# A change to a kernel

A Trainium2 kernel in raw Bass. Each change is traced through the code before it is run; then its result is given, and at the end why.

## The inputs

From the reference program:

~~~python
D_MODEL = 1024
BATCH = 1
SEQ = 512
DEPTH = 2
HEAD_DIM = 64
PLE_DIM = 256
GRID_W = 64
ROPE_THETA = 10000.0
RMS_EPS = 1e-6
D_FF = 2816
A_HEADS = 12
A_KV_HEADS = 4
A_GROUP = A_HEADS // A_KV_HEADS
A_RADIUS = 128
B_PAIRS = ((128, 1), (512, 4), (2048, 16))
B_SLOTS = 4
B_HEADS = B_SLOTS * len(B_PAIRS)
C_HEADS = D_MODEL // HEAD_DIM
NA_KH = 8
NA_KW = 16
A_Q = A_HEADS * HEAD_DIM
A_KV = A_KV_HEADS * HEAD_DIM
B_W = B_HEADS * HEAD_DIM
AB_IN = A_Q + 2 * A_KV + 3 * B_W
AB_OUT = A_Q + B_SLOTS * HEAD_DIM
C_IN = 3 * C_HEADS * HEAD_DIM
C_OUT = C_HEADS * HEAD_DIM
N_EVEN = (DEPTH + 1) // 2
N_ODD = DEPTH // 2
NEG_INF = -1e30
DEPTH_2 = 1
EPS = 1e-6
D_MIX = D_MODEL
HG_HEADS = 4
HG_DK = 128
HG_DV = 128
HG_WIDTH = HG_HEADS * HG_DV
HG_CHUNK = 64
NSA_HEADS = 8
NSA_KV_GROUPS = 2
NSA_HD = 64
NSA_WIDTH = NSA_HEADS * NSA_HD
NSA_KV = NSA_KV_GROUPS * NSA_HD
CMP_BLOCK = 32
CMP_STRIDE = 16
CMP_HIDDEN = 256
SEL_BLOCK = 64
N_SEL = 16
WINDOW = 512
Q_BLOCK = 128
TOP_K = 8
def setup_inputs(seed=0):
    out = dict(first_inputs(seed))
    for name, value in second_inputs(seed + 1).items():
        if name != "x":
            out[name + "_2"] = value
    return out
def setup_inputs(seed=0):
    import zlib
    import numpy as np
    out = dict(_drawn_inputs(seed))
    spreads = {}
    factors = {'sink_a': 56.32,
     'norm1_g_2': 2.969,
     'hg_norm_g_2': 16.467,
     'cmp_pos_k_2': 8.0,
     'cmp_b1_k_2': 60.97,
     'cmp_pos_v_2': 14.085,
     'cmp_b1_v_2': 64.0,
     'final_g_2': 7.93,
     'norm2_g_2': 4.7,
     'router_bias_2': 3.366}
    for name, (base, spread) in spreads.items():
        noise = np.random.default_rng([zlib.crc32(name.encode()), seed]).standard_normal(out[name].shape)
        drawn = base * np.exp(spread * noise) if base else spread * noise
        out[name] = __import__('jax').numpy.asarray(drawn.astype(out[name].dtype))
    for name, factor in factors.items():
        out[name] = (out[name] * factor).astype(out[name].dtype)
    return out
~~~

## The kernel

This version passes the check below. Parts that the changes do not touch are left out, as marked.

~~~python
from contextlib import ExitStack, contextmanager
import numpy as np
import concourse.bass as bass
from concourse import mybir
ALU = mybir.AluOpType
ACT = mybir.ActivationFunctionType
AX = mybir.AxisListType
F32 = mybir.dt.float32
F32R = mybir.dt.float32r
I32 = mybir.dt.int32
BF16 = mybir.dt.bfloat16
P = 128
# ... lines 13 to 71 left out
PART_AT = {n: KD * k for k, n in enumerate(PARTS)}
# ... lines 73 to 97 left out
def block_kernel(nc, dr, out, stop_at=None):
    with ExitStack() as ctx:
# ... lines 100 to 133 left out
        ps_t = ctx.enter_context(nc.psum_tensor("ps", [P, 8 * T], F32))
# ... lines 135 to 141 left out
        ps = tiles(ps_t[:, :], T)
# ... lines 143 to 212 left out
        def plan_ab():
# ... lines 214 to 217 left out
            for p in range(6):
                for t in range(TT):
                    lo, hi = max(t - 1, 0), min(t + 2, TT)
                    n, a, b = (hi - lo) * P, (lo - t + 1) * P, 2 * (len(units) % 2)
                    units.append(dict(
# ... lines 223 to 228 left out
                        pair=p, t=t))
            for p in range(2):
                for t in range(TT):
                    tk = slice(t * P, t * P + P)
                    c0 = [[256 + (4 * g + 2 * p + hf) * HD for g in range(3)] for hf in range(2)]
                    units.append(dict(
# ... lines 235 to 242 left out
                        pair=6 + p, t=t))
            return units
        C_LO = [0, 64, 192, 256]
        def plan_c():
# ... lines 247 to 249 left out
            for p in range(8):
                for t in range(TT):
                    lo, b = C_LO[t], 2 * (len(units) % 2)
                    slot = len(units) // 2 % 3
                    units.append(dict(
# ... lines 255 to 261 left out
                        pair=p, t=t))
# ... lines 263 to 274 left out
        def plan_n():
# ... lines 276 to 280 left out
            for p in range(4):
                for t in range(TT):
                    n, tk = (t + 1) * P, slice(t * P, t * P + P)
                    units.append(dict(
                        mms=[(2 * g + hf, n, qr[rows[hf], p, tk], kk[rows[hf], g, 0:n]) for g in range(2) for hf in range(2)],
                        mask=mask[:, N_MASK + 384 - t * P:N_MASK + 512], n=n, pair=p, t=t, first=t == 0, last=t == TT - 1,
# ... lines 287 to 292 left out
        fo = {n: sem(f"fo_{n}") for n in ("sc_ready", "sc_read", "exps", "pt_ready", "pts_act", "pts_dve", "pv", "out", "rden", "rden_wide")}
        at = pairs = 0
# ... lines 295 to 299 left out
        for name, units in (("ab", plan_ab()), ("c", plan_c())):
            step = 1 if name == "ab" else 2
            for j in range(len(units) + step):
                if j < len(units):
# ... lines 304 to 306 left out
                    un["pieces"] = [(*piece("dve" if (j % 2 == 1 if n == 4 else k == 1) else "act"), 4 * k, min(4 * k + 4, n))
                                    for k in range((n + 3) // 4)]
                if j >= step and units[j - step]["last"]:
                    units[j - step]["spread"] = piece("act")
            FOLDED[name] = dict(units=units, at=at, pairs=pairs, qkv=sem(f"{name}_qkv"))
            at += len(units)
            pairs += units[-1]["pair"] + 1
        att = {n: sem(f"att_{n}") for n in ("mask_in", "qkv", "sc_ready", "sc_read", "exps", "probs", "pt_ready", "pts", "pv", "out",
                                            "c_ready", "c_less", "c_exp", "c_probs")}
        n_units, C_AT, turns_n = plan_n(), 3, 0
        for j, un in enumerate(n_units):
            un["pieces"] = list(range(turns_n, turns_n + un["t"] + 1))
# ... lines 319 to 323 left out
        spread_at = [un["spread"][0] for f in FOLDED.values() for un in f["units"] if un["last"]]
# ... lines 325 to 345 left out
        hg = {n: sem(f"hg_{n}") for n in ("mask_in", "row", "lbe", "decay", "qk", "mul", "rect", "x_near", "x_far", "x_sb", "pv",
                                          "o_sq", "o_sum", "o_std", "o_gain", "o_out", "q", "k")}
        cm = {n: sem(f"cm_{n}") for n in ("blk", "step")}
        rt = {n: sem(f"rt_{n}") for n in ("lg_sig",)}
        moe = {n: sem(f"moe_{n}") for n in ("sil_hid", "dn_in")}
        tab = {n: sem(f"tab_{n}") for n in (
# ... lines 352 to 356 left out
            "pairs",
# ... lines 358 to 404 left out
        before, iota_t = mask[:, 0:P], mask[:, P:P + T]
# ... lines 406 to 449 left out
        def each_unit(eng, phase, part, work=None, lead=None, beside=0, hook=None):
            n = BASE[phase][1]
            step = 6 if phase.startswith("down") else 2
# ... lines 453 to 456 left out
            def turn(i, last):
                for j in range(step):
                    if lead is not None and isinstance(i, int) and j == 1:
                        lead()
                    if not last or j + 2 < step:
                        part(phase, i, step, j + 2, floats((j + 2) % step))
                    if work is not None:
                        work(i, j)
            turns = n // step if ahead else n // step - 1
# ... lines 466 to 485 left out
            if not ahead:
                turn(n // step - 1, True)
        @block.sync
        def _(sp):
# ... lines 490 to 538 left out
            for st in STAGES:
# ... lines 540 to 556 left out
                elif st == "mix_1":
# ... lines 558 to 574 left out
                    for n in range(3, 16):
                        sp.wait_ge(fo["sc_read"], 2 * (FOLDED["c"]["at"] + 2 * (n - 2)))
# ... lines 577 to 682 left out
        def _(pe):
# ... lines 684 to 694 left out
            def keep_clock(bank, n, add=False):
                z = zeros[:, :].bitcast(BF16)
                for _ in range(n):
                    nc.tensor.matmul(ps[:, bank, 0:2 * P], z[:, 0:P], z[:, 0:2 * P], start=not add, stop=not add)
# ... lines 699 to 754 left out
            def dense(phase, operand):
                wh, wl = ([tiles(w[s], P) for s in range(2)] for w in (w_hi, w_lo))
                at = PART_AT[operand]
                def product(s, w, x, k, start=False, stop=False):
                    return nc.tensor.matmul(ps[:, s, :], w[s][:, k, :], x[:, k, :], start=start, stop=stop)
                def upper_x(s, k):
                    pe.wait_ge(x_hi_ready, at + k + 1)
                    product(s, wh, x_hi, k, start=(k == 0))
                    product(s, wl, x_hi, k)
                def lower_x(s, k):
                    pe.wait_ge(x_ready, at + k + 1)
# ... lines 766 to 825 left out
                if operand == "ffn1_0":
                    spread_factor(operand)
                    keep_clock(4, 26)
# ... lines 829 to 893 left out
                            last = three(ps[:, 2 + m, :], wh[:, f - f0, :], wl[:, f - f0, :], hid_hi[:, f, :], hid_lo[:, f, :],
                                         f == 0, f == NF - 1)
                        last.then_inc(units_done, 1)
            def folded(name):
                a = FOLDED[name]
                units, at, evacuated = a["units"], a["at"], {"act": fo["pts_act"], "dve": fo["pts_dve"]}
                v = f"v_{name}"
                pe.wait_ge(evac_done, u(v) + 2 + CHUNKS[v][-1]["first"])
                keep_clock(4 * (len(CHUNKS[v]) % 2 == 0), 12 if name == "ab" else 24)
                pe.wait_ge(a["qkv"], 1)
                def bank_free(k):
                    if k >= 2:
                        eng, n = owner[k - 2]
                        pe.wait_ge(evacuated[eng], n)
                def scores(i):
                    un = units[i]
                    if i > un["before"]:
                        pe.wait_ge(fo["sc_read"], 2 * (at + i - un["before"]))
                    for b, c, n, q, kk in un["mms"]:
                        last = nc.tensor.matmul(ps[:, b, c:c + n], q, kk, start=True, stop=True)
                    last.then_inc(fo["sc_ready"], 1)
                def turn(j):
                    un = units[j]
                    pe.wait_ge(fo["exps"], 2 * (at + j + 1))
                    for k, _, _, c0, c1 in un["pieces"]:
                        bank_free(k)
                        for c in range(c0, c1):
                            hf, at_s, _ = un["chunks"][c]
                            last = nc.tensor.transpose(ps[:, 4 + k % 2, (c - c0) * P:(c - c0) * P + P],
                                                       scores_of(name, j, hf)[:, at_s:at_s + P], eye[:, :])
                        last.then_inc(fo["pt_ready"], 1)
                def values(j):
                    un = units[j]
                    n = a["pairs"] + un["pair"]
                    for _, eng, m, _, _ in un["pieces"]:
                        pe.wait_ge(evacuated[eng], m)
                    if un["first"] and n >= 2:
                        pe.wait_ge(fo["out"], n - 1)
                    if j in (1, len(units) // 2 + 1) and name == "c":
                        pe.wait_ge(v_shifted[j // (len(units) // 2)], 32)
                    nk = len(un["chunks"])
                    for c, (hf, _, v) in enumerate(un["chunks"]):
# ... lines 936 to 943 stand in the diff
                            last = nc.tensor.transpose(ps[:, 4 + k % 2, t * P:t * P + P], rden_wide[n % 2][:, t * P:t * P + P], eye[:, :])
                        last.then_inc(fo["pt_ready"], 1)
                step = 1 if name == "ab" else 2
                late = 3 if name == "ab" else 4
                for i in range(0, len(units) + late, step):
                    if i < len(units):
                        for j in range(i, i + step):
                            scores(j)
                    if i == 0 and name == "ab":
                        keep_clock(7, 12)
                    if 2 <= i <= len(units) + 1:
# ... lines 955 to 962 stand in the diff
                if hd == 0:
                    pe.wait_ge(hg["x_sb"], 2)
                else:
                    pe.wait_ge(hg["o_std"], hd)
                if hd == 2:
                    pe.wait_ge(att["qkv"], 1)
                for t in range(TT):
                    last = nc.tensor.matmul(hg_sum[hd][:, t:t + 1], sq[:, hd % 2, t * P:t * P + P], ones[:, 0:1], start=True, stop=True)
                last.then_inc(hg["o_sum"], 1)
            def head_rows(hd):
                pe.wait_ge(factor, FACTOR_AT[f"head{hd}"] + 1)
                if hd in (1, 2):
                    pe.wait_ge(hg["o_out"], hd)
                token_rows(7 if hd == 3 else 6, hg_inv[hd]).then_inc(factor, 1)
            def gated():
                units = n_units
                pe.wait_ge(att["qkv"], 1)
                pe.wait_ge(hg["x_sb"], 8)
                def turn(k, srcs):
                    if k >= 2:
                        pe.wait_ge(att["pts"], k - 1)
                    for c, src in enumerate(srcs):
                        last = nc.tensor.transpose(ps[:, 4 + k % 2, c * P:c * P + P], src, eye[:, :])
                    last.then_inc(att["pt_ready"], 1)
                for i in range(len(units) + 3):
                    if i < len(units):
                        for k, (b, n, q, kk) in enumerate(units[i]["mms"]):
                            if i > 0:
                                pe.wait_ge(att["sc_read"], 4 * i + k - 3)
                            nc.tensor.matmul(ps[:, b, 0:n], q, kk, start=True, stop=True).then_inc(att["sc_ready"], 1)
                    if i == 0:
                        head_sum(3)
                        head_rows(2)
                    if i == 1:
                        pe.wait_ge(hg["o_std"], 4)
                        pe.wait_ge(hg["o_out"], 3)
                        for un in units:
                            for hf, q, kk, c in un["cmp"]:
                                last = nc.tensor.matmul(ps[:, 6 + hf, c:c + 32], q, kk, start=True, stop=True)
                        last.then_inc(att["c_ready"], 1)
                    if i == 2:
                        pe.wait_ge(att["c_less"], 1)
                        head_rows(3)
# ... lines 1006 to 1014 stand in the diff
                        if j == C_AT:
                            pe.wait_ge(att["c_probs"], 1)
                            for hf in range(2):
                                turn(c_pieces[hf], [c_p[:, T * hf + p * P:T * hf + p * P + P] for p in range(4)])
                    if i >= 3:
                        j = i - 3
                        un = units[j]
                        pe.wait_ge(att["pts"], un["pieces"][-1] + 1)
                        if un["first"] and un["pair"] >= 2:
                            pe.wait_ge(att["out"], un["pair"] - 1)
                        elif un["first"]:
                            pe.wait_ge(*((att["c_less"], 1) if un["pair"] == 0 else (hg["o_out"], 4)))
                        if un["last"] and un["pair"] == 0:
                            pe.wait_ge(att["pts"], c_pieces[-1] + 1)
                        b = 6 + un["pair"] % 2
                        for c, (hf, _, v) in enumerate(un["chunks"]):
                            last = nc.tensor.matmul(ps[64 * hf:64 * hf + 64, b, un["t"] * P:un["t"] * P + P], v,
                                                    n_pt[j % 2][:, c * P:c * P + P], start=(un["first"] and c < 2), stop=False)
                        if un["last"]:
                            for t in range(TT):
                                for hf in range(2):
                                    a = T * hf + un["pair"] * P
                                    last = nc.tensor.matmul(ps[64 * hf:64 * hf + 64, b, t * P:t * P + P], vcmp[:, 2 * t + hf, :],
                                                            c_pt[:, a:a + P], start=False, stop=(t == TT - 1))
                        last.then_inc(att["pv"], 1)
            def hgrn():
                q, v = tiles(big[:, R_HQ:R_HF], T), tiles(big[:, R_VI:R_VSW], T)
                def bank_waits(i):
                    if i == 0:
                        pe.wait_ge(evac_done, u("tok_2") + 2 + CHUNKS["tok_2"][0]["units"])
                    elif i == 16:
                        pe.wait_ge(evac_done, u("tok_2") + 2 + 8)
                    elif i % 16 >= 2:
                        r, hd = hg_step(i - 2)
                        if r < 5:
                            pe.wait_ge(hg["mul"], 10 * (hd // 2) + 2 * r + hd % 2 + 1)
                        else:
                            pe.wait_ge(hg["rect"], 6 * (hd // 2) + 2 * (r - 5) + hd % 2 + 1)
                def scores(i):
                    r, hd = hg_step(i)
                    bank_waits(i)
# ... lines 1056 to 1064 left out
                        else:
                            half = 1 << (r - 1)
                            for a in range(0, P, 2 * half):
                                ks, qs = (slice(t * P + a + d, t * P + a + d + half) for d in (0, half))
                                last = nc.tensor.matmul(o[a:a + half, qs], hg_kw[:, hd, ks], hg_qw[:, hd, qs], start=True, stop=True)
                    last.then_inc(hg["qk"], 1)
                def near(hd):
                    pe.wait_ge(hg["q"], hg_at(7, hd))
                    pe.wait_ge(hg["k"], hg_at(7, hd))
                    if hd == 0:
                        pe.wait_ge(evac_done, u("tok_2") + 2 + 8)
                    elif hd == 2:
                        pe.wait_ge(hg["o_std"], 2)
                    for n, a in enumerate((0, 2)):
                        c = 256 * (hd % 2) + n * P
                        last = nc.tensor.matmul(ps[:, 3, c:c + P], hg_kw[:, hd, a * P:a * P + P], hg_qw[:, hd, a * P + P:a * P + 2 * P],
                                                start=True, stop=True)
                    last.then_inc(hg["x_near"], 1)
                def far(hd):
                    pe.wait_ge(hg["q"], hg_at(8, hd))
                    pe.wait_ge(hg["k"], hg_at(8, hd))
                    if hd == 3:
                        pe.wait_ge(hg["rect"], 11)
                    elif hd >= 1:
                        pe.wait_ge(hg["x_sb"], hd + 2)
                    for a in range(2):
                        last = nc.tensor.matmul(ps[:, 0 if hd == 3 else 2, 256 * a:256 * a + 256], hg_kw[:, hd, a * P:a * P + P],
                                                hg_qw[:, hd, 256:512], start=True, stop=True)
                    last.then_inc(hg["x_far"], 1)
                def values(hd):
                    pe.wait_ge(hg["mul"], 10 * (hd // 2) + 8 + hd % 2 + 1)
                    pe.wait_ge(hg["rect"], 6 * (hd // 2) + 4 + hd % 2 + 1)
                    if hd >= 2:
                        pe.wait_ge(hg["o_out"], hd - 1)
                    for b in range(TT):
                        nc.tensor.matmul(ps[:, 4 + hd % 2, b * P:b * P + P], v[:, b, hd * P:hd * P + P], hg_scores[hd][:, b, :],
                                         start=(b == 0), stop=False)
                def far_values(hd):
                    pe.wait_ge(hg["x_sb"], 4 * (hd // 2) + 3 + hd % 2)
                    for a, (c, w) in enumerate(((0, 384), (384, 256), (640, 128))):
                        last = nc.tensor.matmul(ps[:, 4 + hd % 2, T - w:T], v[:, a, hd * P:hd * P + P], hg_far[hd % 2][:, c:c + w],
# ... lines 1106 to 1111 stand in the diff
                        compress_step(2 * i + 1)
                    elif i == 16:
                        near(0)
                    elif i == 17:
                        near(1)
                    elif i == 18:
                        values(0)
                    elif i == 19:
                        far(0)
                    elif i == 20:
                        values(1)
                    elif i == 21:
                        far_values(0)
                    elif i == 22:
                        far(1)
                    elif i == 23:
                        head_sum(0)
                    elif i == 24:
                        far_values(1)
                    elif i == 25:
                        head_rows(0)
                    elif i == 26:
                        head_sum(1)
                    elif i == 27:
# ... lines 1136 to 1141 stand in the diff
                far(2)
                values(3)
                far(3)
                far_values(2)
                far_values(3)
                head_sum(2)
            def compress_step(n):
                U, kv, q, l = u("cmp"), n // 16, n // 4 % 4, n % 4
                if n == 0:
                    pe.wait_ge(evac_done, u("tok_2") + 2 + CHUNKS["tok_2"][0]["units"])
                if n % 16 == 0:
                    pe.wait_ge(cm["blk"], kv + 1)
                if l == 0:
                    pe.wait_ge(loaded[q % 2], 16 * ((U + 4 * kv + q) // 2 + 1))
                w = tiles(tiles(stage[q % 2], 256)[:, l, :], P)
                for j in range(2):
                    c = (2 * kv + j) * 62
                    last = nc.tensor.matmul(ps[:, 7, c:c + 62], w[:, j, :], cm_blk[kv][4 * q + l],
                                            start=(n % 16 == 0 and j == 0), stop=(n % 16 == 15 and j == 1))
                if l == 3:
                    last.then_inc(units_done, 1)
            def compressed_heads():
                pe.wait_ge(cm["step"], 3)
                for kv in range(2):
                    w2 = tiles(col("w2k" if kv == 0 else "w2v"), HD)
                    hb = cm_x[:, kv * 124:kv * 124 + 124].rearrange("p (j n) -> p j n", j=2)
                    for g in range(2):
                        for j in range(2):
                            if kv == 0:
                                last = nc.tensor.matmul(ps[64 * g:64 * g + 64, 7, 256:256 + N_CMP], w2[:, j, :], hb[:, j, g * 31:g * 31 + 31],
                                                        start=(j == 0), stop=(j == 1))
                                continue
                            for r in range(0, P, 32):
                                last = nc.tensor.matmul(ps[r:r + N_CMP, 7, 320 + g * HD:320 + g * HD + HD],
                                                        hb[:, j, g * 31:g * 31 + 31], w2[:, j, :],
                                                        start=(j == 0), stop=(j == 1))
                last.then_inc(cm["step"], 1)
            def router():
                for k in range(KD):
                    pe.wait_ge(x_hi_ready, PART_AT["norm2"] + k + 1)
                    r = slice(N_EXP * (k % 2), N_EXP * (k % 2 + 1))
# ... lines 1183 to 1237 left out
            def fill_table(t):
                pe.wait_ge(tab["pairs"], t + 1)
# ... lines 1240 to 1271 left out
            def routed():
                more_n = pe.value_load(n_more[0:1, 0:1], min_val=MIN_BLOCKS // 2 - 2, max_val=MAX_BLOCKS // 2 - 2)
                pe.sem_inc(bk["dn"], 1)
                pe.sem_inc(bk["oev"], 2)
                gate_up(0, 0, range(1))
                turn_tokens(1, 1, 16)
                gate_up(0, 0, range(1, 2))
                turn_hidden(0, 0)
                def down(s, i, last=False):
                    pe.wait_ge(bk["hts"], i * 2 + (s + 1))
                    pe.wait_ge(raw_parted[2], i * 2 + (s + 1))
                    pe.wait_ge(bk["oev"], i * 2 + (s + 1))
                    wh, wl = (tiles(last_hi, D), tiles(last_lo, D)) if last else (tiles(raw_hi[2], D), tiles(raw_lo[2], D))
                    for n in range(2):
                        for j in range(2):
                            c = slice(n * T, (n + 1) * T)
                            done = three(ps[:, 4 + 2 * s + n, :], hid_t_hi[s][:, j, :], hid_t_lo[s][:, j, :],
                                         wh[:, j, c], wl[:, j, c], j == 0, j == 1)
                    done.then_inc(bk["dn"], 1)
                with pe.Fori(0, more_n + 1) as i:
                    for s in range(2):
                        turn_tokens(s, i * 2 + (s + 2), i * 16 + 32)
                        gate_up(1 - s, i * 2 + (s + 1))
                        down(s, i)
                        turn_hidden(1 - s, i * 2 + (s + 1))
                gate_up(1, more_n * 2 + 3)
                down(0, more_n + 1)
                turn_hidden(1, more_n * 2 + 3)
                pe.wait_ge(bk["xt"], more_n * 2 + 4)
                pe.wait_ge(moe["dn_in"], 32)
                shared_down(0, True)
                down(1, more_n + 1, last=True)
                def add(t, k):
                    for c in range(2):
                        done = nc.tensor.matmul(ps[:, 2 * t + c, :], eye_w[4 * t + PE_ROWS.index(k)], row[t, k][:, c * T:(c + 1) * T],
                                                start=(k == 2 and t > 0), stop=(k == 7))
                    return done
                pe.wait_ge(row_in[2], 64)
                for t in range(TT):
                    if t % 2 == 0:
                        pe.wait_ge(tab["scaled"], t // 2 + 1)
                    if t >= 2:
                        pe.wait_ge(bk["oev"], more_n * 2 + (3 + t))
# ... lines 1315 to 1320 stand in the diff
                    pe.wait_ge(row_in[t], 64 + 32)
                    for k in LATE:
                        last = add(t, k)
                    last.then_inc(fin["mm"], 1)
            def expert_gu(U, j, ks=range(KD)):
                s = j % 2
                pe.wait_ge(loaded[s], 16 * ((U + j) // 2 + 1))
                w = tiles(stage[s], P)
                for k in ks:
                    last = nc.tensor.matmul(ps[:, j if j < 2 else j + 2, :], w[:, k, :], xn[:, k, :], start=(k == 0), stop=(k == KD - 1))
                if k == KD - 1:
                    last.then_inc(units_done, 1)
            for st in STAGES:
                if st.startswith("ffn"):
                    ffn(st)
                elif st.startswith("ple"):
                    l = st[-1]
                    dense(f"pg_{l}", st)
                    pe.wait_ge(p_step, int(l) * 7 + 1)
                    U = u(f"pp_{l}")
                    pe.wait_ge(evac_done, U + 2)
                    for s in range(2):
                        pe.wait_ge(parted, CUT[f"pp_{l}"] + s + 1)
                        wh, wl = tiles(w_hi[s], T), tiles(w_lo[s], T)
                        for m in range(4):
                            for k in range(2):
                                c, t = slice(m * P, m * P + P), slice(k * T, k * T + T)
                                last = three(ps[:, 4 * s + m, :], wh[:, k, c], wl[:, k, c], p_hi[:, t], p_lo[:, t],
                                             k == 0, k == 1)
                            last.then_inc(units_done if m == 3 else p_step, 1)
                elif st == "mix_0":
                    pe.wait_ge(consts_in, 48)
                    dense("in_ab", st)
                    spread_rstd(st, 0)
                    token_major("v_ab")
                    folded("ab")
                    dense("out_ab", "out_ab")
                elif st == "mix_1":
                    dense("in_c", st)
                    spread_rstd(st, 0)
                    token_major("v_c")
                    folded("c")
                    dense("out_c", "out_c")
# ... lines 1364 to 1369 stand in the diff
                    token_major("tok_2")
                    hgrn()
                    gated()
                    spread_factor("first")
                    dense("out_2", "out_2")
                elif st == "moe":
                    token_major_h()
                    rows_of_gains()
                    router()
                    token_major_tokens()
                    U = u("shared")
                    pe.wait_ge(evac_done, U + 2)
                    pe.wait_ge(tab["tok_sb"], 2 + TT - 1)
                    expert_gu(U, 0, range(4))
                    ranks()
                    expert_gu(U, 0, range(4, KD))
                    turn_blocks()
                    expert_gu(U, 1)
                    fill_table(0)
                    pe.wait_ge(tab["tok_sb"], 2 + TT)
                    expert_gu(U, 2, range(4))
                    fill_table(1)
                    fill_table(2)
                    fill_table(3)
                    expert_gu(U, 2, range(4, KD))
                    expert_gu(U, 3, range(6))
                    pe.wait_ge(moe["sil_hid"], 1)
                    turn_tokens(0, None, 16)
                    expert_gu(U, 3, range(6, KD))
                    routed()
        @block.scalar
        def _(act):
            link = Chain(act, act_own)
            act.dma_start(cols[:, 0:FIRST], dr["cols"][:, 0:FIRST]).then_inc(cols_in, 16)
            act.wait_ge(set_up, 1)
            def upper(phase, turn, step, j, n=UNIT):
                U = BASE[phase][0] + j
                s = U % 2
                act.wait_ge(loaded[s], turn * (8 * step) + 16 * (U // 2 + 1))
                if U >= 2:
                    act.wait_ge(units_done, turn * step + (U - 1))
# ... lines 1411 to 1491 left out
            def folded(name):
                a = FOLDED[name]
                units, at = a["units"], a["at"]
                for i in range(len(units) + 4):
                    if i >= 4 and units[i - 4]["last"]:
                        n = a["pairs"] + units[i - 4]["pair"]
                        k = units[i - 4]["spread"][0]
                        act.wait_ge(fo["pt_ready"], k + 1)
                        if n > 0:
                            act.wait_ge(fo["out"], n)
                        nc.scalar.activation(r_sb, ps[:, 4 + k % 2, :], ACT.Copy).then_inc(fo["pts_act"], 1)
                    if 2 <= i <= len(units) + 1:
                        j = i - 2
                        for k, eng, _, c0, c1 in units[j]["pieces"]:
                            if eng == "act":
                                act.wait_ge(fo["pt_ready"], k + 1)
                                if j >= PT_SLOTS[name]:
                                    act.wait_ge(fo["pv"], at + j + 1 - PT_SLOTS[name])
                                nc.scalar.activation(turned_of(name, j)[:, c0 * P:c1 * P], ps[:, 4 + k % 2, 0:(c1 - c0) * P], ACT.Copy
                                                     ).then_inc(fo["pts_act"], 1)
                    if i < len(units):
                        un = units[i]
                        n = a["pairs"] + un["pair"]
                        negm, den = negm_p[un["pair"] % 2], den_p[un["pair"] % 2]
                        for hf in range(2):
                            k = 4 * hf + un["t"]
                            act.wait_ge(fo["sc_read"], 2 * (at + i) + hf + 1)
                            if hf == 0 and un["first"] and n >= 2:
                                act.wait_ge(fo["rden"], n - 1)
                            width = sum(m[2] for m in un["masks"][hf])
                            p = scores_of(name, i, hf)[:, 0:width]
                            nc.scalar.activation(p, p, ACT.Exp, scale=-1.0, bias=negm[:, k:k + 1], accum_out=den[:, k:k + 1]
                                                 ).then_inc(fo["exps"], 1)
                        if un["last"] and un["sinks"] is not None:
                            if un["pair"] > 0:
                                act.wait_ge(fo["rden"], n)
# ... lines 1528 to 1532 left out
            def gated():
# ... lines 1534 to 1537 left out
                for i in range(len(units) + 2):
                    if i >= 2:
                        j = i - 2
                        if j >= 2:
                            act.wait_ge(att["pv"], j - 1)
                        for m, k in enumerate(units[j]["pieces"]):
# ... lines 1544 to 1547 left out
                    if i < len(units):
# ... lines 1549 to 1551 left out
                        for g in range(2):
                            for hf in range(2):
                                k = 2 * g + hf
                                act.wait_ge(att["sc_read"], 4 * i + k + 1)
# ... lines 1556 to 1571 left out
            def sigmoids():
# ... lines 1573 to 1575 left out
                act.wait_ge(cm["step"], 1)
                nc.scalar.activation(cm_t, cm_t, ACT.Sigmoid, scale=GELU_C).then_inc(cm["step"], 1)
            def hgrn():
# ... lines 1579 to 1588 left out
                def near(hd):
                    act.wait_ge(hg["x_near"], 2 * (hd // 2) + 2)
                    if hd >= 2:
                        act.wait_ge(hg["pv"], hd - 1)
# ... lines 1593 to 1597 left out
                def squares(hd):
                    act.wait_ge(hg["pv"], hd + 1)
# ... lines 1600 to 1632 left out
            for st in STAGES:
# ... lines 1634 to 1667 left out
                elif st == "mix_0":
# ... lines 1669 to 1673 left out
                    for k in range(KD):
                        operand(k, fo["out"], k + 1)
                    weights("out_ab", lead=lambda: second_operand("0") if stop_at != st else None)
                elif st == "mix_1":
# ... lines 1678 to 1681 left out
                    for k in range(KD):
                        operand(k, fo["out"], FOLDED["c"]["pairs"] + k + 1)
# ... lines 1684 to 1805 left out
        def _(pool):
# ... lines 1807 to 1811 left out
            def lower(phase, turn, step, j, n=UNIT):
                s = j % 2
                pool.wait_ge(upper_done, turn * step + (CUT[phase] + j + 1))
# ... lines 1815 to 1841 left out
            def folded(name):
                a = FOLDED[name]
                for un in a["units"]:
                    if un["last"]:
                        n = a["pairs"] + un["pair"]
                        pool.wait_ge(fo["rden"], n + 1)
                        r = rden_p[un["pair"] % 2].rearrange("p (h t) -> p t h", h=2)
                        nc.gpsimd.tensor_copy(rden_wide[n % 2].rearrange("p (t h c) -> p t h c", t=TT, h=2),
                                              r[:, :, :, None].to_broadcast([P, TT, 2, HD])).then_inc(fo["rden_wide"], 1)
            for j in range(2):
                lower(ORDER[0], 0, 2, j)
            for st in STAGES:
# ... lines 1854 to 1872 left out
                else:
# ... lines 1874 to 1876 left out
                    pool.wait_ge(tab["pairs"], 1)
# ... lines 1878 to 1894 left out
                    def scatter(s, at):
                        nc.gpsimd.indirect_dma_start(
                            out=dr["slots"].rearrange("t p k n -> (t p k) n"),
                            out_offset=bass.IndirectOffsetOnAxis(ap=idx[:, at, 1:2], axis=0),
# ... lines 1899 to 1926 left out
        def _(dve):
# ... lines 1928 to 2103 left out
                    dve.sem_inc(evac_done, ch["units"])
            def folded(name):
                a = FOLDED[name]
                units, at = a["units"], a["at"]
# ... lines 2108 to 2110 left out
                for i in range(len(units) + 5):
                    if i < len(units):
                        un = units[i]
                        negm = negm_p[un["pair"] % 2]
                        dve.wait_ge(fo["sc_ready"], at + i + 1)
                        if i >= S_SLOTS[name]:
                            dve.wait_ge(fo["pt_ready"], units[i - S_SLOTS[name]]["pieces"][-1][0] + 1)
                        if name == "c" and i % 2 == 0:
                            dve.wait_ge(c_bias_in[un["bias"] % 3], 16 * (un["bias"] // 3 + 1))
                        parts = len(un["masks"][0])
                        for g in range(parts):
                            for hf in range(2):
                                b, c, n, add, at_s = un["masks"][hf][g]
                                k = 4 * hf + un["t"]
                                nm = negm[:, k:k + 1]
                                least = (nm if g else 3e38 if un["sinks"] is None
                                         else nsink[:, un["sinks"][hf]:un["sinks"][hf] + 1])
                                last = nc.vector.tensor_tensor_reduce(
                                    out=scores_of(name, i, hf)[:, at_s:at_s + n], in0=ps[:, b, c:c + n], in1=add,
                                    scale=-1.0, scalar=least, op0=ALU.add, op1=ALU.min, accum_out=nm)
                                if g == parts - 1:
                                    last.then_inc(fo["sc_read"], 1)
                            if g < parts - 1:
                                link(last)
                    if 2 <= i <= len(units) + 1:
                        j = i - 2
                        for k, eng, _, c0, c1 in units[j]["pieces"]:
                            if eng == "dve":
                                dve.wait_ge(fo["pt_ready"], k + 1)
                                if j >= PT_SLOTS[name]:
                                    dve.wait_ge(fo["pv"], at + j + 1 - PT_SLOTS[name])
                                nc.vector.tensor_copy(turned_of(name, j)[:, c0 * P:c1 * P], ps[:, 4 + k % 2, 0:(c1 - c0) * P]
                                                      ).then_inc(fo["pts_dve"], 1)
                    if 1 <= i <= len(units) and units[i - 1]["last"]:
                        un = units[i - 1]
                        n = a["pairs"] + un["pair"]
                        den = den_p[un["pair"] % 2]
                        dve.wait_ge(fo["exps"], 2 * (at + i))
                        if n >= 2:
                            dve.wait_ge(fo["pt_ready"], spread_at[n - 2] + 1)
                        if un["sinks"] is not None:
                            dve.wait_ge(es_ready, un["pair"] + 1)
                            link(nc.vector.tensor_tensor(den, den, es_p, ALU.add))
                        nc.vector.reciprocal(rden_p[un["pair"] % 2], den).then_inc(fo["rden"], 1)
                    if i >= 5 and units[i - 5]["last"]:
                        un = units[i - 5]
                        dve.wait_ge(fo["pts_act"], un["spread"][2])
                        o, rd, m = ps[:, 6 + un["pair"] % 2, :], r_sb, mixed[:, un["pair"], :]
                        if name == "c":
                            o, rd = (x.rearrange("p (c r) -> p c r", r=8) for x in (o, rd))
                            m = by_column(m)
                        elif un["pair"] >= 6:
                            o, rd = (x.rearrange("p (t i) -> p t i", t=4) for x in (o, rd))
                            m = by_class(m)
                        nc.vector.tensor_tensor(m, o, rd, ALU.mult).then_inc(fo["out"], 1)
            def gated():
                units = n_units
                c32 = lambda ap: ap.rearrange("p (n c) -> p n c", c=32)
                def compressed(step):
                    if step == 0:
                        dve.wait_ge(att["c_ready"], 1)
                        ok = mask[:, None, N_MASK + 512:N_MASK + 640].to_broadcast([P, 4, P])
                        for hf in range(2):
                            ins = nc.vector.tensor_tensor(tiles(c_p[:, T * hf:T * hf + T], P), tiles(ps[:, 6 + hf, :], P), ok, ALU.add)
                        ins.then_inc(att["c_less"], 1)
                    elif step == 1:
                        dve.wait_ge(att["c_less"], 1)
                        link(nc.vector.tensor_reduce(c_max, c32(c_p), AX.X, ALU.max))
                        nc.vector.tensor_tensor(c32(c_p), c32(c_p), c_max[:, :, None].to_broadcast([P, 32, 32]), ALU.subtract
                                                ).then_inc(att["c_less"], 1)
                    elif step == 2:
                        dve.wait_ge(att["c_exp"], 1)
                        link(nc.vector.tensor_reduce(c_den, c32(c_p), AX.X, ALU.add))
                        link(nc.vector.reciprocal(c_fac, c_den))
                        f = c_fac.rearrange("p (h k t) -> p h k t", h=2, k=4)
                        gt = gates.rearrange("p t (h k g) -> p h k t g", h=2, k=4)
                        for hf in range(2):
                            ins = nc.vector.tensor_tensor(f[:, hf], f[:, hf], gt[:, hf, :, :, 0], ALU.mult)
                        link(ins)
                    elif step == 3:
                        nc.vector.tensor_tensor(c32(c_p), c32(c_p), c_fac[:, :, None].to_broadcast([P, 32, 32]), ALU.mult
                                                ).then_inc(att["c_probs"], 1)
                for i in range(len(units) + 4):
                    if i < len(units):
                        un = units[i]
                        if i >= 3:
                            dve.wait_ge(att["pt_ready"], units[i - 3]["pieces"][-1] + 1)
                        for g in range(2):
                            if i == 0 and g == 1:
                                hgrn_head_out(2)
                                hgrn_inverse(3)
                            for hf in range(2):
                                k, n = 2 * g + hf, un["n"]
                                dve.wait_ge(att["sc_ready"], 4 * i + k + 1)
                                nc.vector.tensor_tensor_reduce(
                                    out=n_s[i % 3][:, T * k:T * k + n], in0=ps[:, k, 0:n], in1=un["mask"], scale=-1.0, scalar=3e38,
                                    op0=ALU.add, op1=ALU.min, accum_out=n_neg[i % 2][:, k:k + 1]).then_inc(att["sc_read"], 1)
                    if i == 2:
                        hgrn_head_out(3)
                    for step in {1: (0,), 3: (1,), 4: (2, 3)}.get(i, ()):
                        compressed(step)
                    if 1 <= i <= len(units):
# ... lines 2213 to 2216 left out
                        gt = gates[:, un["t"], :].rearrange("p (h c) -> p h c", h=2)[:, :, 3 * un["pair"] + 1:3 * un["pair"] + 3]
# ... lines 2218 to 2223 left out
                    if i >= 4 and units[i - 4]["last"]:
                        un = units[i - 4]
                        dve.wait_ge(att["pv"], i - 3)
                        nc.vector.tensor_copy(mixed[:, 4 + un["pair"], :], ps[:, 6 + un["pair"] % 2, :]).then_inc(att["out"], 1)
# ... lines 2228 to 2243 left out
            def compress_gelu():
# ... lines 2245 to 2252 left out
                nc.vector.tensor_tensor(cm_t, cm_t, cm_x, ALU.mult).then_inc(cm["step"], 1)
                nc.vector.memset(kcmp, 0.0)
                link(nc.vector.memset(big[:, R_VCMP:R_VCMP + 8 * HD], 0.0))
            def compress_hidden():
                dve.wait_ge(cm["step"], 2)
                nc.vector.tensor_tensor(cm_x, cm_x, cm_t, ALU.mult).then_inc(cm["step"], 1)
            def compress_heads():
                dve.wait_ge(cm["step"], 4)
# ... lines 2261 to 2411 left out
            def tables():
# ... lines 2413 to 2447 left out
                for t in range(TT):
# ... lines 2449 to 2455 left out
                    ins.then_inc(tab["pairs"], 1)
# ... lines 2457 to 2690 left out
def _constants():
# ... lines 2692 to 2696 left out
    step = 4 * (ki - qi)
    mask_ab = np.concatenate(
        [where(np.abs(near) <= 128)] + [where(np.abs(step + d) <= 64) for d in range(-3, 4)]
        + [where(np.abs(step) <= 256), where((np.abs(step) <= 1024) & (step % 16 == 0))], axis=1)
# ... lines 2701 to 2806 left out
~~~

## The check

Each version is built for the chip and then run in the instruction-level simulator with its race detector on. The run must end, and the outputs must be finite and agree with the reference within bounds. A version can fail by a data race, a semaphore race, a deadlock, NaN or inf, wrong values, a read of memory that it has not written, or a refusal by the build. The simulator fills memory that was never written with NaN and refuses most reads of bytes that still belong to an earlier tile.

## Change 1, to the kernel above

~~~diff
--- before.py
+++ after.py
@@ -936,8 +936,10 @@
                         last = nc.tensor.matmul(ps[64 * hf:64 * hf + 64, 6 + un["pair"] % 2, un["t"] * P:un["t"] * P + P], v,
                                                 turned_of(name, j)[:, c * P:c * P + P], start=(c < 2), stop=(c >= nk - 2))
                     last.then_inc(fo["pv"], 1)
+                def spread(j):
+                    un = units[j]
                     if un["last"]:
-                        k = un["spread"][0]
+                        n, k = a["pairs"] + un["pair"], un["spread"][0]
                         pe.wait_ge(fo["rden_wide"], n + 1)
                         bank_free(k)
                         for t in range(TT):
@@ -955,8 +957,10 @@
                         for j in range(i - 2, i - 2 + step):
                             turn(j)
                     if i >= late:
+                        spread(i - late + step - 1)
                         for j in range(i - late, i - late + step):
                             values(j)
+                keep_clock(2, 8)
                 pe.wait_ge(evacuated["act"], units[-1]["spread"][2])
             def head_sum(hd):
                 pe.wait_ge(hg["o_sq"], hd + 1)
@@ -1006,9 +1010,13 @@
                     if 2 <= i <= len(units) + 1:
                         j = i - 2
                         un = units[j]
-                        if j == 2:
+                        if j == 0:
+                            keep_clock(4, 10)
+                        elif j in (2, 3):
                             pe.wait_ge(att["pts"], un["pieces"][0] - 1)
-                            keep_clock(4 + un["pieces"][0] % 2, 24)
+                            keep_clock(4 + un["pieces"][0] % 2, 24 if j == 2 else 10)
+                        elif j >= len(units) - 2:
+                            keep_clock(0, 10)
                         pe.wait_ge(att["probs"], j + 1)
                         for m, k in enumerate(un["pieces"]):
                             turn(k, [n_s[j % 3][:, a:a + P] for _, a, _ in un["chunks"][4 * m:4 * m + 4]])
@@ -1106,6 +1114,8 @@
                                                 start=False, stop=(a == 2))
                     last.then_inc(hg["pv"], 1)
                 for i in range(32):
+                    if i in (29, 30):
+                        keep_clock(2, 4)
                     scores(i)
                     if i < 16:
                         compress_step(2 * i)
@@ -1136,6 +1146,7 @@
                         compressed_heads()
                     elif i == 28:
                         head_rows(1)
+                keep_clock(2, 8)
                 near(2)
                 near(3)
                 values(2)
@@ -1315,6 +1326,7 @@
                     add(t, 2).then_inc(fin["part"], 1)
                 shared_down(1, False)
                 shared_down(2, False)
+                keep_clock(0, 36, add=True)
                 for t in range(TT):
                     if t == 3:
                         shared_down(t, False)
@@ -1364,6 +1376,7 @@
                 elif st == "mix_2":
                     pe.wait_ge(evac_done, u("in_2") + 1)
                     weighted_sum()
+                    keep_clock(4, 14)
                     spread_factor("norm1")
                     dense("in_2", "norm1")
                     norm_sum("first")
~~~

### Trace

1. The diff, hunk by hunk.
 - Hunk 1: in PE `folded`, the 1/denominator transposes leave `values(j)` and become `spread(j)` (banks 4 and 5, `rden_wide`, `pt_ready`).
 - Hunk 2: `spread(i - late + step - 1)` is called before the `values` loop, and `keep_clock(2, 8)` follows the loop (bank 2).
 - Hunk 3: PE `gated` gets `keep_clock` at j 0 (bank 4), at j 2 and 3 (bank 4 or 5), and at the last two j (bank 0).
 - Hunk 4: `keep_clock(2, 4)` in `hgrn` at i 29 and 30.
 - Hunk 5: `keep_clock(2, 8)` before `near(2)`.
 - Hunk 6: `keep_clock(0, 36, add=True)` in `routed`.
 - Hunk 7: `keep_clock(4, 14)` in `mix_2`.

2. Does the new call hit the right unit? In "ab", step is 1 and late is 3, so trip i calls spread(i-3). In "c", step is 2 and late is 4, so trip i calls spread(i-3), which is odd. Each pair has four t values, so its last unit has index 3, 7, 11 and so on. Every last unit is met once. `n` is now bound inside `spread`.

3. Does the piece numbering still match? The plan gives unit j its pieces and then the spread of unit j-step. In "ab", trip i turns unit i-2 and then spreads unit i-3. In "c", it turns i-2 and i-1 and then spreads i-3. Both match the plan, so the `pt_ready` counts still name the same pieces.

4. Can `spread` deadlock by coming earlier? It waits `rden_wide` n+1, which comes from Pool after `rden` n+1, which DVE raises after `exps` 2*(at+j+1). The next last-unit chain on DVE waits for its `exps`, for an earlier spread and, with sinks, for `es_ready`. None of what `spread(j)` itself waits for needs values(j). `bank_free(k)` needs the evacuation of piece k-2, whose transposes were issued earlier; its `pv` wait names a unit PT_SLOTS back. That constant is not printed, but the order of turn against values is unchanged. No cycle appears in the printed lines.

5. Who tells DVE that the values of a pair are complete? DVE does, for units[i-5] last:
 `dve.wait_ge(fo["pts_act"], un["spread"][2])`
 and then reads `o = ps[:, 6 + un["pair"] % 2, :]` and `r_sb`. There is no `fo["pv"]` wait in that branch. ACT raises that `pts_act` after `act.wait_ge(fo["pt_ready"], k + 1)` and `fo["out"]` n, again with no `pv` wait. In the old order the `pt_ready` of the spread came from a transpose issued after the matmuls of values(j). The Trainium skill, in "TensorE: Matmul & The Clock Gate", states that matmuls start and end in program order, so that increment covered the values.

6. In the new order the spread transposes come first. Follow the last unit of "ab": 6*4 + 2*4 = 32 units, index 31, pair 7, bank 7. On PE trip i = 34:
 - spread(31) waits `rden_wide` 8, transposes, and increments `pt_ready`.
 - values(31) then waits for its pieces and writes `ps[..., 7, 384:512]`, then increments `pv` to 32.

 ACT trip 35 sees `pt_ready` k+1 and copies `r_sb`. DVE trip 36 sees `pts_act` and multiplies from bank 7. Nothing on this chain depends on values(31).

7. Could another DVE or ACT wait cover it? Piece copies wait `pv` at `at + j + 1 - PT_SLOTS`, with j at most 31, so they ask for at most 32 - PT_SLOTS. Any slot count of at least one leaves the 32nd `pv` unwaited. The DVE trips 34 to 36 have no scores, and their piece branch ends at i = 33. The `pt_ready` waits of DVE name transposes that PE issued before values(31). PE's own wait after the loop, `evacuated["act"]`, holds only PE. The read of bank 7 columns 384:512 on all partitions is therefore unordered with PE's writes there.

8. The same holds at the end of "c": 32 units, spread(31) then values(30) and values(31). For inner pairs the cover depends on the unprinted PT_SLOTS and on which pieces belong to DVE. The last pair alone is enough for the fault. It is also a PE write against a VectorE read of one bank and quadrant, which the PSUM page of the Trainium skill describes as a collision with wrong data.

9. Hunk 2's `keep_clock(2, 8)`: bank 2 last held scores of unit 31. turn(31) waited `exps` for unit 31, and ACT's exps followed `sc_read`. The reads are done; this one closes.

10. Hunk 3 at j = 0 is trip 2. Bank 4 held hg head 2; PE waited `o_out` 3 at i = 1, so the DVE read is over. At j = 2 and 3 the line waits `pts` `pieces[0] - 1`, which frees that bank's former piece k-2.

11. Hunk 3 at j >= len-2, with 16 units: j = 14 is trip i = 16. `keep_clock(0, 10)` is issued before `att["probs"]` 15 is waited. Scores of unit 15 were written to bank 0 at trip 15 with `sc_ready` 61. The highest `sc_read` waited is 4*15 + 3 - 3 = 60, which covers unit 14. The `probs` wait of trip 15 is 14, and the `pts` waits name units up to 12. DVE may still be reading `ps[:, 0, 0:512]` for unit 15 (`sc_read` 61), while the zeros go into columns 0:256. This is a second unordered overwrite.

12. Hunks 4 and 5: bank 2 was last used by far(1) at i = 22; far_values(1) at i = 24 waited `x_sb` 4, the evacuation of that bank. `scores` banks lie in left-out lines, and near uses bank 3. Nothing printed opens a fault.

13. Hunk 6: with `add=True` neither start nor stop is set, so zeros are added to bank 0 columns 0:256, after `add(0, 2)` opened the group. The value is unchanged and stays before `fin["mm"]`. Hunk 7: bank 4 after `in_2`'s evac wait; the lines of its other users are partly left out, and it is not needed for the verdict.

14. Weighing: the missing order in the "ab" tail (steps 6 and 7) is met first in `mix_0`, exists on every schedule as an unordered pair, and would be flagged before any output is compared. The race in `gated` (step 11) is later and of the same kind. The forecast is a data race: DVE reads accumulator bank 7 without any wait that covers the last unit's value matmuls.

Verdict before the run: it fails with a data race (chance of passing: 3 in 100).

### Result

The version failed with a data race.

~~~text
PsumBankConflict: PSUM bank conflict (core 0): DVE READ(ps) and the earlier PE WRITE(ps) both use PSUM bank 7, partitions 0-31, and nothing orders them: the earlier instruction is PE instruction #2994 and engine DVE is only synchronized with PE instructions through #2983.
Prior Instruction I-2957 :  PE Matmult out=[dt.float32@ps_set+3968:[[4096, 64], [1, 128]]] in=[dt.float32@s_buf_set+2816:[[4224, 128], [1, 128]], dt.float32@big_set+14208:[[16384, 128], [1, 64]]] start_tensor_calc=False stop_tensor_calc=True tile_size=(128, 64) tile_position=(0, 0) 
Current Instruction I-11505 : DVE TensorTensor wait:S[fo_pts_act]>=42 out=[dt.float32@mixed_buf_set+3584:[[4096, 128], [1, 4], [4, 128]]] in=[dt.float32@ps_set+3584:[[4096, 128], [1, 512]], dt.float32@acc_set:[[512, 128], [1, 512]]] op=AluOpType.mult  update:S[fo_out]++1
~~~

## Trying a fix

Steps 5 to 7 found it: the DVE TensorTensor passes fo_pts_act at 42 without covering the bank 7 Matmult, PE #2994, beyond DVE's #2983. A `fo["pv"]` wait supplies the order and keeps `spread` early. Step 11's bank 0 overwrite needs `att["sc_read"]` 61.

~~~diff
--- before.py
+++ after.py
@@ -1017,4 +1017,5 @@
                             keep_clock(4 + un["pieces"][0] % 2, 24 if j == 2 else 10)
                         elif j >= len(units) - 2:
+                            pe.wait_ge(att["sc_read"], 4 * len(units) - 3)
                             keep_clock(0, 10)
                         pe.wait_ge(att["probs"], j + 1)
@@ -2169,4 +2170,5 @@
                         un = units[i - 5]
                         dve.wait_ge(fo["pts_act"], un["spread"][2])
+                        dve.wait_ge(fo["pv"], at + i - 4)
                         o, rd, m = ps[:, 6 + un["pair"] % 2, :], r_sb, mixed[:, un["pair"], :]
                         if name == "c":
~~~

For unit i-5, `at + i - 4` counts its own value matmuls, so both tails are ordered; PE reaches them without this `out`, so no cycle appears. The 61st `sc_read` is unit 15's bank 0 read, and its scores were issued a trip earlier. The main remaining risk is a fault the first one hid: the fillers on bank 4 in `mix_2` and bank 2 in `hgrn` rest on left-out lines. A pass is likely. Chance of passing: 81 in 100.

The patched version passed the check.

The run confirms that both waits end cleanly in the simulator; it was not run on a chip. The `pv` wait cures the fault and keeps `spread` early. The `sc_read` wait of 61 mends step 11's overwrite, which no run tested alone, and holds the bank 0 fillers until that read is done. The fillers on banks 2 and 4 were not tested alone, and their safety still rests partly on left-out lines.

## Why change 1 failed

The deciding rule, from the message, is that accesses by two engines to the same partitions of one PSUM bank must be ordered, a write being one of them here; this read needs the finished sum, so it must come after PE's write. Before the change, the spread's `pt_ready` came from a transpose behind the value matmuls, and matmuls complete in program order, so it covered them too. On a chip, DVE may multiply an unfinished sum, and the PSUM page of the Trainium skill says colliding reads mostly return wrong data (not run).

The trace in hindsight. The forecast was right. Steps 5 to 7 decided it.

Step 8 is too wide about inner pairs. For most of them DVE's `sc_ready` wait in the same trip names scores that PE issued after the values, whatever PT_SLOTS is. For pair 6 of "ab" the wait of DVE trip 31, one trip earlier, does so. Only pair 6 of "c" lacks such a wait: `scores(31)` and `values(27)` share PE trip 30, scores first, so its cover rests on left-out piece counts. The new `pv` wait settles it.

Step 13 is false where it says "after `add(0, 2)` opened the group": the code has `start=(k == 2 and t > 0)`, which is False for t = 0. Bank 0's group must be opened earlier, likely by `shared_down(0, True)`, whose body is left out.

Step 4 kept only turn against values, though spread against values changed. Step 12 rested on left-out bank lines. The patched version keeps these orders and passed, which settles them for the simulator.

Step 11's second fault is sound on the code, though not run separately.

To carry over. When an increment moves ahead of matmuls on PE, list each consumer that relied on it to cover those matmuls, and check, above all at the last unit, that another wait still orders it after them, on their own semaphore or on a later one of PE. Filler matmuls into a bank must be ordered after another engine's last read there, by a wait of their own or by one that PE has already passed.
